# A change to a kernel

A Trainium2 kernel in Tile. Each change is traced through the code before it is run; then its result is given, and at the end why.

## The inputs

From the reference program:

~~~python
D_MODEL = 1024
BATCH = 1
SEQ = 512
DEPTH = 2
HEAD_DIM = 64
SWA_Q_HEADS = 8
SWA_KV_HEADS = 2
WINDOW = 128
BLOCK = 128
DIFF_HEADS = 4
DIFF_QK_DIM = 64
DIFF_V_DIM = 2 * DIFF_QK_DIM
D_FF = ((8 * D_MODEL // 3 + 127) // 128) * 128
CONV_WIDTH = 3
ROPE_THETA = 10000.0
EPS = 1e-6
NEG = -1e30
SWA_Q = SWA_Q_HEADS * HEAD_DIM
SWA_KV = SWA_KV_HEADS * HEAD_DIM
DIFF_Q = DIFF_HEADS * 2 * DIFF_QK_DIM
DIFF_V = DIFF_HEADS * DIFF_V_DIM
IN_COLS = SWA_Q + 2 * SWA_KV + 2 * DIFF_Q + DIFF_V
MIX_WIDTH = SWA_Q + DIFF_V
kernel_name = "hybrid_swa_sink_diffattn_convglu"
_drawn_inputs = setup_inputs
def setup_inputs(seed: int = 0) -> dict:
    key = jax.random.key(seed)
    ks = jax.random.split(key, 20)
    f32 = jnp.float32
    nrm = lambda k, shp, sc: jax.random.normal(k, shp, f32) * sc
    L = DEPTH
    return {
        "x": nrm(ks[0], (BATCH, SEQ, D_MODEL), 1.0),
        "g_attn": 1.0 + nrm(ks[1], (L, D_MODEL), 0.02),
        "w_in": nrm(ks[2], (L, D_MODEL, IN_COLS), D_MODEL ** -0.5),
        "qn_a": 1.0 + nrm(ks[3], (L, HEAD_DIM), 0.02),
        "kn_a": 1.0 + nrm(ks[4], (L, HEAD_DIM), 0.02),
        "sink": nrm(ks[5], (L, SWA_Q_HEADS), 0.5),
        "qn_b": 1.0 + nrm(ks[6], (L, DIFF_QK_DIM), 0.02),
        "kn_b": 1.0 + nrm(ks[7], (L, DIFF_QK_DIM), 0.02),
        "lq1": nrm(ks[8], (L, DIFF_QK_DIM), 0.1),
        "lk1": nrm(ks[9], (L, DIFF_QK_DIM), 0.1),
        "lq2": nrm(ks[10], (L, DIFF_QK_DIM), 0.1),
        "lk2": nrm(ks[11], (L, DIFF_QK_DIM), 0.1),
        "subln": 1.0 + nrm(ks[12], (L, DIFF_V_DIM), 0.02),
        "w_out": nrm(ks[13], (L, MIX_WIDTH, D_MODEL), MIX_WIDTH ** -0.5),
        "g_ffn": 1.0 + nrm(ks[14], (L, D_MODEL), 0.02),
        "w_up": nrm(ks[15], (L, D_MODEL, 2 * D_FF), D_MODEL ** -0.5),
        "conv_w": nrm(ks[16], (L, CONV_WIDTH, D_FF), CONV_WIDTH ** -0.5),
        "conv_b": nrm(ks[17], (L, D_FF), 0.02),
        "w_down": nrm(ks[18], (L, D_FF, D_MODEL), D_FF ** -0.5),
    }
def setup_inputs(seed=0):
    import zlib
    import numpy as np
    out = dict(_drawn_inputs(seed))
    spreads = {}
    factors = {'qn_a': 8.0,
     'kn_a': 8.0,
     'sink': 8.0,
     'qn_b': 4.513,
     'kn_b': 4.176,
     'lq1': 4.022,
     'lk2': 3.483,
     'subln': 4.042,
     'g_ffn': 3.007,
     'conv_b': 4.45}
    for name, (base, spread) in spreads.items():
        noise = np.random.default_rng([zlib.crc32(name.encode()), seed]).standard_normal(out[name].shape)
        drawn = base * np.exp(spread * noise) if base else spread * noise
        out[name] = __import__('jax').numpy.asarray(drawn.astype(out[name].dtype))
    for name, factor in factors.items():
        out[name] = (out[name] * factor).astype(out[name].dtype)
    return out
~~~

## The kernel

This version passes the check below. Parts that the changes do not touch are left out, as marked.

~~~python
import math
from contextlib import ExitStack
import numpy as np
import concourse.bass as bass
import concourse.tile as tile
from concourse import mybir
from concourse._compat import with_exitstack
F32 = mybir.dt.float32
F32R = mybir.dt.float32r
AF = mybir.ActivationFunctionType
ALU = mybir.AluOpType
AX = mybir.AxisListType.X
P = 128
S = 512
D = 1024
NK = D // P
NT = S // P
DEPTH = 2
HD = 64
D_FF = 2816
NF = D_FF // P
EPS = 1e-6
NEG = -1e30
FF_PARTS = ((0, 12), (12, 22))
CHUNKS = ("akv", "aq0", "aq1", "bv0", "bq0", "bk0", "bv1", "bq1", "bk1")
CW = 256
ATT = 92.0
AHEAD = 3
LAG = 2
RP = 7
YP = 3
SMP = 12
EARLY_IN = 4
FIRST_SQ = 4
N_COL = NK + NK + 3 * NF + NF + 1
N_ROW = 4 * HD + 8 + 4 * HD
# ... lines 37 to 53 left out
):
    nc = tc.nc
    PSUM = bass.MemoryType.PSUM
    const = ctx.enter_context(tc.tile_pool(name="const", bufs=1))
    sb = ctx.enter_context(tc.tile_pool(name="sb", bufs=1))
    ps = ctx.enter_context(tc.tile_pool(name="ps", bufs=1, space=PSUM))
    def pair(name):
        return sb.tile([P, 2, S], F32R, tag="pair", bufs=8, name=name)
    def keep(name):
        return sb.tile([P, 2, S], F32R, tag="keep", bufs=10, name=name)
    def hid(name, part):
        return sb.tile([P, S], F32R, tag=f"hid{part}", bufs=NK, name=name)
    def prob(name):
        return sb.tile([P, S], F32R, tag="prob", bufs=6, name=name)
    def tmp(name, n=S):
        return sb.tile([P, n], F32, tag="tmp", bufs=7, name=name)
    def rp(name):
        return sb.tile([P, CW], F32, tag="rp", bufs=RP, name=name)
    def yp(name):
        return sb.tile([P, CW], F32, tag="yp", bufs=YP, name=name)
    def small(name, n):
        return sb.tile([P, n], F32, tag="small", bufs=28, name=name)
    def smp(name, n):
        return sb.tile([P, n], F32, tag="smp", bufs=SMP, name=name)
    def mm(name):
        return ps.tile([P, S], F32, tag="mm", bufs=2, name=name)
    def at(name):
        return ps.tile([P, S], F32, tag="at", bufs=4, name=name)
    def accum(name):
        return ps.tile([P, S], F32, tag="acc", bufs=1, name=name)
    def tq(name):
        return ps.tile([P, S], F32, tag="tq", bufs=1, name=name)
    cyc = {"i": 0}
    def wide(name):
        cyc["i"] += 1
        return (mm, at, at)[cyc["i"] % 3](name)
    def run(gen):
        for _ in gen:
            pass
    def chain(*gens):
        for g in gens:
            yield from g
    def weave(*tracks):
        live = [[g, total, 0.0, None] for g, total in tracks]
        while live:
            free = [v for v in live if v[3] is None or v[3]()]
            tr = min(free, key=lambda v: v[2] / v[1])
            try:
                step = next(tr[0])
                tr[3] = step if callable(step) else None
                if tr[3] is None:
                    tr[2] += step
            except StopIteration:
                live.remove(tr)
    x_sb = [const.tile([P, S], F32, name=f"x{k}") for k in range(NK)]
    x_v = xT.rearrange("(k p) s -> p k s", p=P)
    out_v = out.rearrange("(k p) s -> p k s", p=P)
    ident = const.tile([P, P], F32, name="ident")
    cols = const.tile([P, DEPTH, N_COL], F32, name="cols")
    rope_sb = const.tile([P, 2, NT, HD], F32, name="rope_sb")
    mask_sb = const.tile([P, 3 * P], F32, name="mask_sb")
    ones = const.tile([P, 1], F32, name="ones")
    nhalf = const.tile([P, 1], F32, name="nhalf")
# ... lines 117 to 132 left out
        for pi, (f0, f1) in enumerate(FF_PARTS):
# ... lines 134 to 141 left out
    def emit_unit():
        i = state["emitted"]
        src, (k, n), kind = units[i]
        raw = sb.tile([P, k, n], F32, tag="wr", bufs=2, name=f"wr{i}")
        hi = sb.tile([P, k, n], F32R, tag="wh", bufs=3, name=f"wh{i}")
        lo = sb.tile([P, k, n], F32R, tag="wl", bufs=3, name=f"wl{i}")
# ... lines 148 to 154 left out
    def next_unit():
        while state["emitted"] < min(len(units), state["used"] + 1 + AHEAD):
            emit_unit()
        u = ready[state["used"]]
        state["used"] += 1
        return u
    def mm3(acc, a, b, start, stop):
        nc.tensor.matmul(acc, lhsT=a[0], rhs=b[0], start=start, stop=False)
        nc.tensor.matmul(acc, lhsT=a[0], rhs=b[1], start=False, stop=False)
        nc.tensor.matmul(acc, lhsT=a[1], rhs=b[0], start=False, stop=stop)
    class Norm:
        def __init__(self, l, base, name):
            self.l, self.base, self.name = l, base, name
            self.first = l == 0 and base == 0
            self.x = []
            self.hi = [None] * NK
            self.lo = [None] * NK
            self.part = [sb.tile([P, S], F32, tag="sum", bufs=1, name=f"{name}_sum")]
        def add(self, k, x):
            g = cols[:, self.l, self.base + k:self.base + k + 1]
            self.hi[k] = hid(f"{self.name}_h{k}", 0)
            self.lo[k] = hid(f"{self.name}_l{k}", 1)
            nc.scalar.activation(self.hi[k], x, AF.Copy, scale=g)
            nc.vector.scalar_tensor_tensor(out=self.lo[k], in0=x, scalar=g, in1=self.hi[k],
                                           op0=ALU.mult, op1=ALU.subtract)
            self.x.append(x)
        def square(self, k):
            if self.first and k == FIRST_SQ:
                self.part.append(tmp(f"{self.name}_sum2"))
            sq = self.part[-1] if k == 0 or self.first and k == FIRST_SQ else tmp(f"{self.name}_q{k}")
            if self.first and k < FIRST_SQ:
                nc.gpsimd.tensor_tensor(out=sq, in0=self.x[k], in1=self.x[k], op=ALU.mult)
            else:
                nc.scalar.activation(sq, self.x[k], AF.Square)
            if sq is not self.part[-1]:
                eng = nc.vector if self.first and k >= FIRST_SQ else nc.gpsimd
                eng.tensor_tensor(out=self.part[-1], in0=self.part[-1], in1=sq, op=ALU.add)
# ... lines 192 to 203 left out
    def rsqrt(o, i):
        nc.gpsimd.tensor_tensor(out=o, in0=i, in1=nhalf.broadcast_to([P, i.shape[1]]), op=ALU.pow)
    def split_out(hi, lo, src):
        nc.scalar.copy(hi, src)
        nc.vector.tensor_tensor(out=lo, in0=src, in1=hi, op=ALU.subtract)
    warm = const.tile([P, 1], F32, name="warm")
    nc.scalar.activation(warm, ones, AF.Copy, scale=ones)
# ... lines 211 to 225 left out
    for l in range(depth):
        lam_init = 0.8 - 0.6 * math.exp(-0.3 * l)
        rows = sb.tile([P, N_ROW], F32, tag="rows", bufs=1, name=f"rows{l}")
        nc.sync.dma_start(rows, row_par[l:l + 1, :].partition_broadcast(P))
        tabs = [None] * 4
        def make_tabs(which):
            for i in which:
                tabs[i] = sb.tile([P, 2, NT, HD], F32, tag=f"tab{i}", bufs=1, name=f"tab{l}_{i}")
# ... lines 234 to 244 left out
        sink = rows[:, 256:264]
        nsink = sb.tile([P, 8], F32, tag="nsink", bufs=2, name=f"nsink{l}")
# ... lines 247 to 255 left out
        nlam = sb.tile([P, 1], F32, tag="nlam", bufs=2, name=f"nlam{l}")
# ... lines 257 to 261 left out
        h_in = norm
        def project(name, done, alloc):
            w = [next_unit(), next_unit()]
            for t in range(NT):
                bank = alloc(f"pj{l}_{name}_{t}")
                for k in range(NK):
                    mm3(bank[:, :CW],
                        (h_in.hi[k][:, t * P:(t + 1) * P], h_in.lo[k][:, t * P:(t + 1) * P]),
                        (w[k // 4][0][:, k % 4, :], w[k // 4][1][:, k % 4, :]), k == 0, k == NK - 1)
                    if k % 4 == 3:
                        if k == NK - 1:
                            done(bank, t)
                        yield 1.3
        def qk_out(bank, t, n, tab, dst, nm, rq):
            nh = n // HD
            nm = f"{nm}{l}_{t}"
            if n == P:
                raw = bank
            else:
                raw = rp(f"raw_{nm}")
                nc.scalar.activation(raw, bank[:, :n], AF.Copy, scale=r_tok[:, t:t + 1])
            sq = rp(f"sq_{nm}")[:, :n]
            nc.scalar.activation(sq, raw, AF.Square)
            ss = smp(f"ss_{nm}", nh)
            nc.vector.tensor_reduce(out=ss, in_=sq.rearrange("p (h d) -> p h d", d=HD), axis=AX, op=ALU.add)
            sv = smp(f"sv_{nm}", nh)
            rv = raw.rearrange("p (h d) -> p h d", d=HD)
            if rq is None:
                nc.vector.tensor_scalar(out=sv, in0=ss, scalar1=1.0 / HD, scalar2=EPS, op0=ALU.mult, op1=ALU.add)
                rs = smp(f"rs_{nm}", nh)
                rsqrt(rs, sv)
                nc.vector.tensor_tensor(out=rv, in0=rv, in1=rs.unsqueeze(2).broadcast_to([P, nh, HD]), op=ALU.mult)
            else:
                nc.vector.tensor_scalar(out=sv, in0=ss, scalar1=EPS * HD, scalar2=None, op0=ALU.add)
                rsqrt(rq, sv)
            tb = sq
            sv_ = tab[:, 1, t].rearrange("p (two d) -> p two d", two=2).unsqueeze(1).broadcast_to([P, nh, 2, 32])
            (nc.vector if nm[1] == "a" else nc.gpsimd).tensor_tensor(out=tb.rearrange("p (h two d) -> p h two d", two=2, d=32),
                                    in0=raw.rearrange("p (h two d) -> p h two d", two=2, d=32)[:, :, ::-1, :],
                                    in1=sv_, op=ALU.mult)
            cv = tab[:, 0, t].unsqueeze(1).broadcast_to([P, nh, HD])
            nc.gpsimd.tensor_tensor(out=rv, in0=rv, in1=cv, op=ALU.mult)
            nc.gpsimd.tensor_tensor(out=raw, in0=raw, in1=tb, op=ALU.add)
            tr = tq(f"tr_{nm}")
            nb = n // P
            for b in range(nb):
                nc.tensor.transpose(tr[:, b * P:(b + 1) * P], raw[:, b * P:(b + 1) * P], ident)
            split_out(dst[0][:, :, t * P:(t + 1) * P] if nb > 1 else dst[0][:, t * P:(t + 1) * P],
                      dst[1][:, :, t * P:(t + 1) * P] if nb > 1 else dst[1][:, t * P:(t + 1) * P],
                      tr[:, :n].rearrange("p (b q) -> p b q", q=P) if nb > 1 else tr[:, :n])
        def v_out(src, hi, lo, t):
            nc.scalar.activation(hi, src, AF.Copy, scale=r_tok[:, t:t + 1])
            nc.vector.scalar_tensor_tensor(out=lo, in0=src, scalar=r_tok[:, t:t + 1], in1=hi,
                                           op0=ALU.mult, op1=ALU.subtract)
        ka_t, va_t = keep(f"ka{l}"), keep(f"va{l}")
        ka = (ka_t[:, 0], ka_t[:, 1])
        va = (va_t[:, 0], va_t[:, 1])
        def akv_done(bank, t):
            raw = rp(f"raw_kv{l}_{t}")
            nc.scalar.activation(raw, bank[:, :CW], AF.Copy, scale=r_tok[:, t:t + 1])
            split_out(va[0][:, t * P:(t + 1) * P], va[1][:, t * P:(t + 1) * P], raw[:, P:])
            qk_out(raw[:, :P], t, P, tabs[1], ka, "ka", None)
        run(project("akv", akv_done, at))
        rqa = sb.tile([P, NT, 4, 2], F32, tag="rqa", bufs=1, name=f"rqa{l}")
        rqb = sb.tile([P, NT, 4, 2], F32, tag="rqb", bufs=1, name=f"rqb{l}")
        qa = [(pair(f"qah{l}_{i}"), pair(f"qal{l}_{i}")) for i in range(2)]
        def proj_a(i, alloc):
            yield from project(f"aq{i}", lambda bank, t: qk_out(
                bank, t, CW, tabs[0], qa[i], f"qa{i}", rqa[:, t, 2 * i:2 * i + 2, :].rearrange("p a b -> p (a b)")), alloc)
        qk = {}
        banks = iter((mm, mm, at, at, at, at, mm, mm))
        run(proj_a(0, lambda name: next(banks)(name)))
        run(proj_a(1, lambda name: next(banks)(name)))
        y_hi = [None] * 8
        y_lo = [None] * 8
        ya = [(keep(f"yh{l}_{i}"), keep(f"yl{l}_{i}")) for i in range(2)]
        for i in range(4):
            y_hi[i], y_lo[i] = ya[i // 2][0][:, i % 2], ya[i // 2][1][:, i % 2]
        def a_scores(ip, qb):
            kb0, kb1 = max(qb - 1, 0), min(qb + 2, NT)
            n = (kb1 - kb0) * P
            m0 = (kb0 - qb + 1) * P
            nm = f"a{l}_{ip}_{qb}"
            q, k = qa[ip], ka
            mx = small(f"mx_{nm}", 4)
            so = []
            for i in range(2):
                sc = [at(f"sc_{nm}_{i}_{g}") for g in range(2)]
                for j, (u, v) in enumerate(((0, 0), (0, 1), (1, 0))):
                    for g in range(2):
                        rs = slice(g * HD, (g + 1) * HD)
                        nc.tensor.matmul(sc[g][:, :n], lhsT=q[u][rs, i, qb * P:(qb + 1) * P],
                                         rhs=k[v][rs, kb0 * P:kb1 * P], start=j == 0, stop=j == 2)
                for g in range(2):
                    s = tmp(f"so_{nm}_{i}_{g}")
                    nc.vector.tensor_tensor_reduce(out=s[:, :n], in0=sc[g][:, :n], in1=mask_sb[:, m0:m0 + n],
                                                   op0=ALU.add, op1=ALU.max, scale=1.0, scalar=-3.0e38,
                                                   accum_out=mx[:, 2 * i + g:2 * i + g + 1])
                    so.append(s)
                yield 1.0
            by_g = lambda v: v.rearrange("p (g i) -> p i g", g=2)[:, 2 * ip:2 * ip + 2, :]
            pairs = lambda v: v.rearrange("p (i g) -> p i g", g=2)
            rq = rqa[:, qb, 2 * ip:2 * ip + 2, :]
            ngm = small(f"ng_{nm}", 4)
            nc.vector.tensor_tensor(out=pairs(mx), in0=pairs(mx), in1=rq, op=ALU.mult)
            nc.vector.scalar_tensor_tensor(out=pairs(ngm), in0=pairs(mx), scalar=-1.0, in1=by_g(nsink),
                                           op0=ALU.mult, op1=ALU.min)
            dn = small(f"dn_{nm}", 4)
            nc.vector.tensor_tensor(out=pairs(dn), in0=pairs(ngm), in1=by_g(sink), op=ALU.add)
            es = small(f"es_{nm}", 4)
            nc.scalar.activation(es, dn, AF.Exp)
            ls = small(f"ls_{nm}", 4)
            for i in range(4):
                nc.scalar.activation(so[i][:, :n], so[i][:, :n], AF.Exp, bias=ngm[:, i:i + 1],
                                     scale=rqa[:, qb, 2 * ip + i // 2, i % 2:i % 2 + 1],
                                     accum_out=ls[:, i:i + 1])
            nc.vector.tensor_tensor(out=ls, in0=ls, in1=es, op=ALU.add)
            rl = small(f"rl_{nm}", 4)
            nc.vector.reciprocal(rl, ls)
            for i in range(4):
                nc.vector.tensor_scalar(out=so[i][:, :n], in0=so[i][:, :n], scalar1=rl[:, i:i + 1], scalar2=None,
                                        op0=ALU.mult)
            a_so[ip, qb] = so
        def a_values(ip, qb):
            kb0, kb1 = max(qb - 1, 0), min(qb + 2, NT)
            nkb = kb1 - kb0
            nm = f"a{l}_{ip}_{qb}"
            so = a_so.pop((ip, qb))
            pv = accum(f"pv_{nm}")
            pb = []
            for b in range(nkb):
                tr = at(f"pt_{nm}_{b}")
                for g in range(2):
                    for i in range(2):
                        o = (2 * g + i) * P
                        nc.tensor.transpose(tr[:, o:o + P], so[2 * i + g][:, b * P:(b + 1) * P], ident)
                ph = prob(f"ph_{nm}_{b}")
                pl = prob(f"pl_{nm}_{b}")
                split_out(ph, pl, tr)
                pb.append((ph, pl))
                yield 0.5
            for b in range(nkb):
                kb = kb0 + b
                mm3(pv, (va[0][:, kb * P:(kb + 1) * P], va[1][:, kb * P:(kb + 1) * P]), pb[b],
                    b == 0, b == nkb - 1)
                yield 0.65
            for g in range(2):
                rs = slice(g * HD, (g + 1) * HD)
                o = slice(qb * P, (qb + 1) * P)
                split_out(ya[ip][0][rs, :, o], ya[ip][1][rs, :, o],
                          pv[rs, g * 2 * P:(g + 1) * 2 * P].rearrange("p (a q) -> p a q", q=P))
        a_so = {}
        vb = {}
        def bv_done(half, bank, t):
            if t % 2 == 0:
                v = keep(f"vb{l}_{half}_{t}")
                vb[half, t // 2] = (v[:, 0], v[:, 1])
            o = slice(t % 2 * CW, t % 2 * CW + CW)
            v_out(bank[:, :CW], vb[half, t // 2][0][:, o], vb[half, t // 2][1][:, o], t)
        b_st = {}
        def b_scores(half, qb, j):
            h = 2 * half + j
            if j == 0:
                b_st[half, qb] = small(f"bl{l}_{half}_{qb}", 4)
            lsum = b_st[half, qb]
            nm = f"b{l}_{h}_{qb}"
            mx = small(f"mx_{nm}", 2)
            rq = rqb[:, qb, h, :]
            q, k = qk[half]
            e = []
            sc = [at(f"sc_{nm}_{c}") for c in range(2)]
            for i, (u, v) in enumerate(((0, 0), (0, 1), (1, 0))):
                for c in range(2):
                    rs = slice(c * HD, (c + 1) * HD)
                    nc.tensor.matmul(sc[c], lhsT=q[u][rs, j, qb * P:(qb + 1) * P], rhs=k[v][rs, j, :],
                                     start=i == 0, stop=i == 2)
            for c in range(2):
                nc.vector.tensor_reduce(out=mx[:, c:c + 1], in_=sc[c], axis=AX, op=ALU.max)
            nc.vector.scalar_tensor_tensor(out=mx, in0=mx, scalar=-1.0, in1=rq, op0=ALU.mult, op1=ALU.mult)
            for c in range(2):
                e.append(tmp(f"e_{nm}_{c}"))
                nc.scalar.activation(e[c], sc[c], AF.Exp, bias=mx[:, c:c + 1], scale=rq[:, c:c + 1],
                                     accum_out=lsum[:, 2 * j + c:2 * j + c + 1])
                yield 0.65
            rl = small(f"rl_{nm}", 1)
            nc.vector.reciprocal(rl, lsum[:, 2 * j + 1:2 * j + 2])
            al = small(f"al_{nm}", 1)
            nc.vector.tensor_scalar(out=al, in0=lsum[:, 2 * j:2 * j + 1], scalar1=rl, scalar2=nlam,
                                    op0=ALU.mult, op1=ALU.mult)
            nc.vector.scalar_tensor_tensor(out=e[0], in0=e[1], scalar=al, in1=e[0], op0=ALU.mult, op1=ALU.add)
            b_st[half, qb, j] = e[0]
        def b_values(half, qb, j):
# ... lines 454 to 459 left out
            tr = (mm if half and j else at)(f"wt_{nm}")
            for b in range(NT):
                nc.tensor.transpose(tr[:, b * P:(b + 1) * P], w[:, b * P:(b + 1) * P], ident)
            wh, wl = prob(f"wth_{nm}"), prob(f"wtl_{nm}")
            split_out(wh, wl, tr)
            yield 0.5
            for first in (True, False):
                for b in range(NT):
                    vh, vl = (v[:, b % 2 * CW + j * P:b % 2 * CW + j * P + P] for v in vb[half, b // 2])
                    o = slice(b * P, (b + 1) * P)
                    if first:
                        nc.tensor.matmul(yb[:, j * P:(j + 1) * P], lhsT=wh[:, o], rhs=vh, start=b == 0, stop=False)
                        nc.tensor.matmul(yb[:, j * P:(j + 1) * P], lhsT=wh[:, o], rhs=vl, start=False, stop=False)
                    else:
                        nc.tensor.matmul(yb[:, j * P:(j + 1) * P], lhsT=wl[:, o], rhs=vh, start=False, stop=b == NT - 1)
            yield 1.3
        def b_norm(half, qb):
            nm = f"yb{l}_{half}_{qb}"
            yb = b_st.pop((half, qb, "acc"))[:, :2 * P]
            lsum = b_st.pop((half, qb)).rearrange("p (t c) -> p t c", c=2)[:, :, 0]
            le = small(f"le_{nm}", 2)
            nc.vector.scalar_tensor_tensor(out=le, in0=lsum, scalar=EPS / (1.0 - lam_init) ** 2, in1=lsum,
                                           op0=ALU.mult, op1=ALU.mult)
            y = yp(f"y_{nm}")
            nc.scalar.copy(y, yb)
            sq = yp(f"sq_{nm}")
            nc.scalar.activation(sq, y, AF.Square)
            ss = small(f"ss_{nm}", 2)
            nc.vector.tensor_reduce(out=ss, in_=sq.rearrange("p (t d) -> p t d", d=P), axis=AX, op=ALU.add)
            g2 = (1.0 - lam_init) ** 2
            nc.vector.scalar_tensor_tensor(out=ss, in0=ss, scalar=1.0 / (P * g2), in1=le, op0=ALU.mult, op1=ALU.add)
            rr = small(f"rr_{nm}", 2)
            rsqrt(rr, ss)
            yv = y.rearrange("p (t d) -> p t d", d=P)
            nc.vector.tensor_tensor(out=yv, in0=yv, in1=rr.unsqueeze(2).broadcast_to([P, 2, P]), op=ALU.mult)
            yield 0.1
            tr = tq(f"tr_{nm}")
            for j in range(2):
                nc.tensor.transpose(tr[:, j * P:(j + 1) * P], y[:, j * P:(j + 1) * P], ident)
            if qb == 0:
                yh, yl = keep(f"yh{l}_b{half}"), keep(f"yl{l}_b{half}")
                b_st[half, "y"] = (yh, yl)
                for j in range(2):
                    y_hi[4 + 2 * half + j], y_lo[4 + 2 * half + j] = yh[:, j], yl[:, j]
            yh, yl = (v[:, :, qb * P:(qb + 1) * P] for v in b_st[half, "y"])
            trv = tr[:, :2 * P].rearrange("p (a q) -> p a q", q=P)
            sg = cols[:, l, c3:c3 + 1]
            nc.scalar.activation(yh, trv, AF.Copy, scale=sg)
            nc.vector.scalar_tensor_tensor(out=yl, in0=trv, scalar=sg, in1=yh, op0=ALU.mult, op1=ALU.subtract)
            b_st["yb", half, qb] = True
            yield 0.25
        def attend():
            seq = [("a", qb, ip) for ip in range(2) for qb in range(NT)]
            seq += [(half, qb, j) for half in range(2) for qb in range(NT) for j in range(2)]
            waiting, norms = [], []
            def values():
                kind, qb, j = waiting.pop(0)
                if kind == "a":
                    yield from a_values(j, qb)
                    if (qb, j) == (NT - 1, 1):
                        b_st["ya"] = True
                else:
                    yield from b_values(kind, qb, j)
                    while norms:
                        yield from norms.pop(0)
                    if j == 1:
                        norms.append(b_norm(kind, qb))
                        yield next(norms[0])
            for kind, qb, j in seq:
                if kind == "a":
                    yield from a_scores(j, qb)
                else:
                    if (qb, j) == (0, 0):
                        yield lambda: ("done", kind) in qk
                    yield from b_scores(kind, qb, j)
                waiting.append((kind, qb, j))
                while len(waiting) > (1 if kind == "a" else LAG):
                    yield from values()
            while waiting:
                yield from values()
            while norms:
                yield from norms.pop(0)
        def proj_b(half):
            qk[half] = ((pair(f"bqh{l}_{half}"), pair(f"bql{l}_{half}")), (pair(f"bkh{l}_{half}"), pair(f"bkl{l}_{half}")))
            yield from project(f"bv{half}", lambda bank, t: bv_done(half, bank, t), mm)
            yield from project(f"bq{half}", lambda bank, t: qk_out(
                bank, t, CW, tabs[2], qk[half][0], f"bq{half}",
                rqb[:, t, 2 * half:2 * half + 2, :].rearrange("p a b -> p (a b)")), mm)
            yield from project(f"bk{half}", lambda bank, t: qk_out(
                bank, t, CW, tabs[3], qk[half][1], f"bk{half}", None), mm)
            qk["done", half] = True
        norm = Norm(l, c0, f"nf{l}")
        def out_pass(p, alloc):
            k0, nk = ((0, 4), (4, 2))[p]
            yield lambda: ("ya" if p == 0 else ("yb", 0, NT - 1)) in b_st
            for d in range(NK):
                if d * nk % 8 == 0:
                    w = next_unit()
                acc = alloc(f"wo{l}_{p}_{d}")
                for k in range(nk):
                    kk = d * nk % 8 + k
                    mm3(acc, (w[0][:, kk, :], w[1][:, kk, :]), (y_hi[k0 + k], y_lo[k0 + k]), k == 0, k == nk - 1)
                    if k % 2:
                        yield 1.3
                nc.vector.tensor_tensor(out=x_sb[d], in0=x_sb[d], in1=acc, op=ALU.add)
        def out_last(half, w, alloc):
            yield lambda: ("yb", 1, 2 * half + 1) in b_st
            o = slice(half * CW, (half + 1) * CW)
            for d in range(NK):
                acc = alloc(f"wo{l}_2_{half}_{d}")[:, :CW]
                wh, wl = w[d // 4]
                for i, (a, y) in enumerate(((wh, y_hi), (wl, y_hi), (wh, y_lo))):
                    for k in range(2):
                        nc.tensor.matmul(acc, lhsT=a[:, 2 * d % 8 + k, :], rhs=y[6 + k][:, o],
                                         start=i + k == 0, stop=i + k == 3)
                nc.vector.tensor_tensor(out=x_sb[d][:, o], in0=x_sb[d][:, o], in1=acc, op=ALU.add)
                yield 0.65
                if half:
                    norm.add(d, x_sb[d])
                    if d > 1:
                        norm.square(d - 2)
        w_last = []
        def out_tail():
            yield lambda: ("yb", 1, 1) in b_st
            w_last.extend([next_unit(), next_unit()])
            yield from out_last(0, w_last, mm)
        weave((attend(), ATT),
              (chain(proj_b(0), proj_b(1), out_pass(0, mm), out_pass(1, mm), out_tail()), 98.6))
        run(out_last(1, w_last, wide))
        norm.square(NK - 2)
        norm.square(NK - 1)
# ... lines 591 to 600 left out
        for pi, (f0, f1) in enumerate(FF_PARTS):
            act = []
            for f in range(f0, f1):
# ... lines 604 to 617 left out
                nc.vector.scalar_tensor_tensor(out=cv, in0=g[:, 0:S], scalar=cw[0], in1=cv, op0=ALU.mult, op1=ALU.add)
                nc.vector.scalar_tensor_tensor(out=cv, in0=g[:, 2:S + 2], scalar=cw[2], in1=cv, op0=ALU.mult, op1=ALU.add)
                nc.scalar.activation(cv, cv, AF.Silu)
                nc.gpsimd.tensor_tensor(out=cv, in0=cv, in1=rb, op=ALU.mult)
                nc.vector.tensor_tensor(out=cv, in0=cv, in1=acc[1], op=ALU.mult)
                a = (pair if f % 2 else keep)(f"act{l}_{f}")
                split_out(a[:, 0], a[:, 1], cv)
                act.append((a[:, 0], a[:, 1]))
            last = pi == len(FF_PARTS) - 1
            for d in range(NK):
# ... lines 628 to 645 left out
def _lay_out(inp):
    a = {k: np.asarray(v) for k, v in inp.items()}
    L = DEPTH
# ... lines 649 to 652 left out
    qb0, kb0, vb0 = 768, 1280, 1792
# ... lines 654 to 668 left out
    for i, (f0, f1) in enumerate(FF_PARTS):
# ... lines 670 to 681 left out
    tab = np.stack([np.concatenate([c, c], 1), np.concatenate([-s, s], 1)]).astype(np.float32)
    tab = np.ascontiguousarray(tab.reshape(2, NT, P, HD).transpose(2, 0, 1, 3))
# ... lines 684 to 689 left out
def _build(nc, arrays, depth=DEPTH):
    ap = {n: nc.dram_tensor(n, v.shape, F32, kind="ExternalInput").ap() for n, v in arrays.items()}
    out = nc.dram_tensor("outT", (D, S), F32, kind="ExternalOutput").ap()
    with tile.TileContext(nc, schedule_with_timeline_sim=True) as tc:
        kernel_body(
            tc, ap["xT"], ap["w_in"], ap["w_out0"], ap["w_out1"], ap["w_up"],
            tuple(ap[f"w_down{i}"] for i in range(len(FF_PARTS))), ap["col_par"], ap["row_par"],
            ap["rope"], ap["mask"], ap["ident"], out, depth)
def kernel(**inputs):
    import concourse.bacc as bacc
    from concourse.bass_utils import run_bass_kernel_spmd
    arrays = {**_lay_out(inputs), **_shape_constants()}
    nc = bacc.Bacc("TRN2", target_bir_lowering=False, num_devices=1)
    _build(nc, arrays)
    r = run_bass_kernel_spmd(nc, [arrays], core_ids=[0])
    return np.ascontiguousarray(r.results[0]["outT"].T)[None]
~~~

## The check

Each version is built for the chip and then run in the instruction-level simulator with its race detector on. The run must end, and the outputs must be finite and agree with the reference within bounds. A version can fail by a data race, a semaphore race, a deadlock, NaN or inf, wrong values, a read of memory that it has not written, or a refusal by the build. The simulator fills memory that was never written with NaN and refuses most reads of bytes that still belong to an earlier tile. Tile gives a tile its slot at its first write; tiles of one tag take their slots in the order in which the code first writes them, while other ready work may be reordered; a deadlock over slots is found when the kernel is built.

## Change 1, to the kernel above

~~~diff
--- before.py
+++ after.py
@@ -24,10 +24,11 @@
 FF_PARTS = ((0, 12), (12, 22))
 CHUNKS = ("akv", "aq0", "aq1", "bv0", "bq0", "bk0", "bv1", "bq1", "bk1")
 CW = 256
-ATT = 92.0
+ATT = 73.0
+REST = 107.0
 AHEAD = 3
 LAG = 2
-RP = 7
+RP = 4
 YP = 3
 SMP = 12
 EARLY_IN = 4
@@ -57,10 +58,14 @@
     const = ctx.enter_context(tc.tile_pool(name="const", bufs=1))
     sb = ctx.enter_context(tc.tile_pool(name="sb", bufs=1))
     ps = ctx.enter_context(tc.tile_pool(name="ps", bufs=1, space=PSUM))
-    def pair(name):
-        return sb.tile([P, 2, S], F32R, tag="pair", bufs=8, name=name)
-    def keep(name):
-        return sb.tile([P, 2, S], F32R, tag="keep", bufs=10, name=name)
+    def blk(name, dtype=F32R):
+        return sb.tile([P, 2, S], dtype, tag="blk", bufs=10, name=name)
+    def kset(name):
+        return sb.tile([P, 4, S], F32R, tag="kk", bufs=3, name=name)
+    def rd(name):
+        return sb.tile([P, 2 * CW], F32, tag="rd", bufs=2, name=name)
+    def qd(name):
+        return sb.tile([P, S], F32R, tag="qd", bufs=4, name=name)
     def hid(name, part):
         return sb.tile([P, S], F32R, tag=f"hid{part}", bufs=NK, name=name)
     def prob(name):
@@ -272,13 +277,11 @@
                         if k == NK - 1:
                             done(bank, t)
                         yield 1.3
-        def qk_out(bank, t, n, tab, dst, nm, rq):
+        def normed(bank, t, raw, tab, nm, rq, twice=None):
+            n = raw.shape[1]
             nh = n // HD
             nm = f"{nm}{l}_{t}"
-            if n == P:
-                raw = bank
-            else:
-                raw = rp(f"raw_{nm}")
+            if bank is not None:
                 nc.scalar.activation(raw, bank[:, :n], AF.Copy, scale=r_tok[:, t:t + 1])
             sq = rp(f"sq_{nm}")[:, :n]
             nc.scalar.activation(sq, raw, AF.Square)
@@ -301,140 +304,159 @@
                                     in1=sv_, op=ALU.mult)
             cv = tab[:, 0, t].unsqueeze(1).broadcast_to([P, nh, HD])
             nc.gpsimd.tensor_tensor(out=rv, in0=rv, in1=cv, op=ALU.mult)
-            nc.gpsimd.tensor_tensor(out=raw, in0=raw, in1=tb, op=ALU.add)
+            if twice is None:
+                nc.gpsimd.tensor_tensor(out=raw, in0=raw, in1=tb, op=ALU.add)
+            else:
+                both = lambda v: v.rearrange("p (h d) -> p h d", d=HD).unsqueeze(2).broadcast_to([P, nh, 2, HD])
+                nc.gpsimd.tensor_tensor(out=twice.rearrange("p (h u d) -> p h u d", u=2, d=HD), in0=both(raw),
+                                        in1=both(tb), op=ALU.add)
+        def k_twice(bank, t, raw, tab, nm, hi, lo):
+            nh = raw.shape[1] // HD
+            tw = rd(f"tw_{nm}{l}_{t}")[:, :nh * P]
+            normed(bank, t, raw, tab, nm, None, tw)
+            tr = tq(f"tr_{nm}{l}_{t}")
+            for h in range(nh):
+                nc.tensor.transpose(tr[:, h * P:(h + 1) * P], tw[:, h * P:(h + 1) * P], ident)
+            split_out(hi[:, :, t * P:(t + 1) * P], lo[:, :, t * P:(t + 1) * P],
+                      tr[:, :nh * P].rearrange("p (h q) -> p h q", q=P))
+        def q_stack(pairs, nm):
             tr = tq(f"tr_{nm}")
-            nb = n // P
-            for b in range(nb):
-                nc.tensor.transpose(tr[:, b * P:(b + 1) * P], raw[:, b * P:(b + 1) * P], ident)
-            split_out(dst[0][:, :, t * P:(t + 1) * P] if nb > 1 else dst[0][:, t * P:(t + 1) * P],
-                      dst[1][:, :, t * P:(t + 1) * P] if nb > 1 else dst[1][:, t * P:(t + 1) * P],
-                      tr[:, :n].rearrange("p (b q) -> p b q", q=P) if nb > 1 else tr[:, :n])
+            for i, q in enumerate(pairs):
+                nc.tensor.transpose(tr[:, i * P:(i + 1) * P], q, ident)
+            trv = tr[:, :2 * P].rearrange("p (i q) -> p i q", q=P)
+            st = qd(f"q_{nm}").rearrange("p (i c q) -> p i c q", c=2, q=P)
+            for c in range(2):
+                a, o = slice(c * HD, (c + 1) * HD), slice((1 - c) * HD, (2 - c) * HD)
+                nc.scalar.copy(st[a, :, c], trv[a])
+                nc.vector.tensor_tensor(out=st[o, :, c], in0=trv[a], in1=st[a, :, c], op=ALU.subtract)
+            return st
         def v_out(src, hi, lo, t):
             nc.scalar.activation(hi, src, AF.Copy, scale=r_tok[:, t:t + 1])
             nc.vector.scalar_tensor_tensor(out=lo, in0=src, scalar=r_tok[:, t:t + 1], in1=hi,
                                            op0=ALU.mult, op1=ALU.subtract)
-        ka_t, va_t = keep(f"ka{l}"), keep(f"va{l}")
-        ka = (ka_t[:, 0], ka_t[:, 1])
-        va = (va_t[:, 0], va_t[:, 1])
+        ka = kset(f"ka{l}")
+        va = blk(f"va{l}").rearrange("p a s -> p (a s)").rearrange("p (t x e) -> p t x e", t=NT, e=HD)
         def akv_done(bank, t):
             raw = rp(f"raw_kv{l}_{t}")
             nc.scalar.activation(raw, bank[:, :CW], AF.Copy, scale=r_tok[:, t:t + 1])
-            split_out(va[0][:, t * P:(t + 1) * P], va[1][:, t * P:(t + 1) * P], raw[:, P:])
-            qk_out(raw[:, :P], t, P, tabs[1], ka, "ka", None)
+            split_out(va[:, t, 0:4:3, :], va[:, t, 1:3, :], raw[:, P:].rearrange("p (g e) -> p g e", e=HD))
+            k_twice(None, t, raw[:, :P], tabs[1], "ka", ka[:, 0:2], ka[:, 2:4])
         run(project("akv", akv_done, at))
         rqa = sb.tile([P, NT, 4, 2], F32, tag="rqa", bufs=1, name=f"rqa{l}")
         rqb = sb.tile([P, NT, 4, 2], F32, tag="rqb", bufs=1, name=f"rqb{l}")
-        qa = [(pair(f"qah{l}_{i}"), pair(f"qal{l}_{i}")) for i in range(2)]
+        def q_tile(name):
+            return blk(name, F32).rearrange("p a s -> p (a s)").rearrange("p (t c) -> p t c", t=NT)
+        qa = [q_tile(f"qa{l}_{i}") for i in range(2)]
         def proj_a(i, alloc):
-            yield from project(f"aq{i}", lambda bank, t: qk_out(
-                bank, t, CW, tabs[0], qa[i], f"qa{i}", rqa[:, t, 2 * i:2 * i + 2, :].rearrange("p a b -> p (a b)")), alloc)
+            yield from project(f"aq{i}", lambda bank, t: normed(
+                bank, t, qa[i][:, t], tabs[0], f"qa{i}",
+                rqa[:, t, 2 * i:2 * i + 2, :].rearrange("p a b -> p (a b)")), alloc)
         qk = {}
         banks = iter((mm, mm, at, at, at, at, mm, mm))
         run(proj_a(0, lambda name: next(banks)(name)))
         run(proj_a(1, lambda name: next(banks)(name)))
         y_hi = [None] * 8
         y_lo = [None] * 8
-        ya = [(keep(f"yh{l}_{i}"), keep(f"yl{l}_{i}")) for i in range(2)]
+        ya = [(blk(f"yh{l}_{i}"), blk(f"yl{l}_{i}")) for i in range(2)]
         for i in range(4):
             y_hi[i], y_lo[i] = ya[i // 2][0][:, i % 2], ya[i // 2][1][:, i % 2]
-        def a_scores(ip, qb):
+        def a_scores(g, qb):
             kb0, kb1 = max(qb - 1, 0), min(qb + 2, NT)
             n = (kb1 - kb0) * P
             m0 = (kb0 - qb + 1) * P
-            nm = f"a{l}_{ip}_{qb}"
-            q, k = qa[ip], ka
+            nm = f"a{l}_{g}_{qb}"
+            if g == 0:
+                a_q[qb] = [q_stack([qa[i][:, qb, :P], qa[i][:, qb, P:]], f"{nm}_{i}") for i in range(2)]
+                yield 0.45
             mx = small(f"mx_{nm}", 4)
             so = []
-            for i in range(2):
-                sc = [at(f"sc_{nm}_{i}_{g}") for g in range(2)]
-                for j, (u, v) in enumerate(((0, 0), (0, 1), (1, 0))):
-                    for g in range(2):
-                        rs = slice(g * HD, (g + 1) * HD)
-                        nc.tensor.matmul(sc[g][:, :n], lhsT=q[u][rs, i, qb * P:(qb + 1) * P],
-                                         rhs=k[v][rs, kb0 * P:kb1 * P], start=j == 0, stop=j == 2)
-                for g in range(2):
-                    s = tmp(f"so_{nm}_{i}_{g}")
-                    nc.vector.tensor_tensor_reduce(out=s[:, :n], in0=sc[g][:, :n], in1=mask_sb[:, m0:m0 + n],
-                                                   op0=ALU.add, op1=ALU.max, scale=1.0, scalar=-3.0e38,
-                                                   accum_out=mx[:, 2 * i + g:2 * i + g + 1])
-                    so.append(s)
-                yield 1.0
-            by_g = lambda v: v.rearrange("p (g i) -> p i g", g=2)[:, 2 * ip:2 * ip + 2, :]
-            pairs = lambda v: v.rearrange("p (i g) -> p i g", g=2)
-            rq = rqa[:, qb, 2 * ip:2 * ip + 2, :]
+            for i in range(4):
+                sc = at(f"sc_{nm}_{i}")
+                for u in range(2):
+                    nc.tensor.matmul(sc[:, :n], lhsT=a_q[qb][i // 2][:, i % 2, g], rhs=ka[:, 2 * u + g, kb0 * P:kb1 * P],
+                                     start=u == 0, stop=u == 1)
+                s = tmp(f"so_{nm}_{i}")
+                nc.vector.tensor_tensor_reduce(out=s[:, :n], in0=sc[:, :n], in1=mask_sb[:, m0:m0 + n],
+                                               op0=ALU.add, op1=ALU.max, scale=1.0, scalar=-3.0e38,
+                                               accum_out=mx[:, i:i + 1])
+                so.append(s)
+                yield 0.3
+            rq = rqa[:, qb, :, g]
             ngm = small(f"ng_{nm}", 4)
-            nc.vector.tensor_tensor(out=pairs(mx), in0=pairs(mx), in1=rq, op=ALU.mult)
-            nc.vector.scalar_tensor_tensor(out=pairs(ngm), in0=pairs(mx), scalar=-1.0, in1=by_g(nsink),
+            nc.vector.tensor_tensor(out=mx, in0=mx, in1=rq, op=ALU.mult)
+            nc.vector.scalar_tensor_tensor(out=ngm, in0=mx, scalar=-1.0, in1=nsink[:, 4 * g:4 * g + 4],
                                            op0=ALU.mult, op1=ALU.min)
             dn = small(f"dn_{nm}", 4)
-            nc.vector.tensor_tensor(out=pairs(dn), in0=pairs(ngm), in1=by_g(sink), op=ALU.add)
+            nc.vector.tensor_tensor(out=dn, in0=ngm, in1=sink[:, 4 * g:4 * g + 4], op=ALU.add)
             es = small(f"es_{nm}", 4)
             nc.scalar.activation(es, dn, AF.Exp)
             ls = small(f"ls_{nm}", 4)
             for i in range(4):
                 nc.scalar.activation(so[i][:, :n], so[i][:, :n], AF.Exp, bias=ngm[:, i:i + 1],
-                                     scale=rqa[:, qb, 2 * ip + i // 2, i % 2:i % 2 + 1],
-                                     accum_out=ls[:, i:i + 1])
+                                     scale=rqa[:, qb, i, g:g + 1], accum_out=ls[:, i:i + 1])
             nc.vector.tensor_tensor(out=ls, in0=ls, in1=es, op=ALU.add)
             rl = small(f"rl_{nm}", 4)
             nc.vector.reciprocal(rl, ls)
             for i in range(4):
                 nc.vector.tensor_scalar(out=so[i][:, :n], in0=so[i][:, :n], scalar1=rl[:, i:i + 1], scalar2=None,
                                         op0=ALU.mult)
-            a_so[ip, qb] = so
-        def a_values(ip, qb):
+            a_so[g, qb] = so
+        def a_values(g, qb):
             kb0, kb1 = max(qb - 1, 0), min(qb + 2, NT)
             nkb = kb1 - kb0
-            nm = f"a{l}_{ip}_{qb}"
-            so = a_so.pop((ip, qb))
+            nm = f"a{l}_{g}_{qb}"
+            so = a_so.pop((g, qb))
             pv = accum(f"pv_{nm}")
             pb = []
             for b in range(nkb):
                 tr = at(f"pt_{nm}_{b}")
-                for g in range(2):
-                    for i in range(2):
-                        o = (2 * g + i) * P
-                        nc.tensor.transpose(tr[:, o:o + P], so[2 * i + g][:, b * P:(b + 1) * P], ident)
+                for i in range(4):
+                    nc.tensor.transpose(tr[:, i * P:(i + 1) * P], so[i][:, b * P:(b + 1) * P], ident)
                 ph = prob(f"ph_{nm}_{b}")
                 pl = prob(f"pl_{nm}_{b}")
                 split_out(ph, pl, tr)
                 pb.append((ph, pl))
-                yield 0.5
+                yield 0.45
             for b in range(nkb):
-                kb = kb0 + b
-                mm3(pv, (va[0][:, kb * P:(kb + 1) * P], va[1][:, kb * P:(kb + 1) * P]), pb[b],
-                    b == 0, b == nkb - 1)
-                yield 0.65
-            for g in range(2):
-                rs = slice(g * HD, (g + 1) * HD)
+                v = va[:, kb0 + b, 2 * g:2 * g + 2, :].rearrange("p x e -> p (x e)")
+                for p in pb[b]:
+                    nc.tensor.matmul(pv, lhsT=v, rhs=p, start=b == 0 and p is pb[b][0],
+                                     stop=b == nkb - 1 and p is pb[b][1])
+                yield 0.46
+            rs, ro = slice(g * HD, (g + 1) * HD), slice((1 - g) * HD, (2 - g) * HD)
+            y = tmp(f"y_{nm}")
+            nc.scalar.copy(y[rs, :S], pv[ro])
+            nc.vector.tensor_tensor(out=y[rs, :S], in0=pv[rs], in1=y[rs, :S], op=ALU.add)
+            for ip in range(2):
                 o = slice(qb * P, (qb + 1) * P)
                 split_out(ya[ip][0][rs, :, o], ya[ip][1][rs, :, o],
-                          pv[rs, g * 2 * P:(g + 1) * 2 * P].rearrange("p (a q) -> p a q", q=P))
-        a_so = {}
+                          y[rs, 2 * ip * P:(2 * ip + 2) * P].rearrange("p (a q) -> p a q", q=P))
+        a_so, a_q = {}, {}
         vb = {}
         def bv_done(half, bank, t):
             if t % 2 == 0:
-                v = keep(f"vb{l}_{half}_{t}")
-                vb[half, t // 2] = (v[:, 0], v[:, 1])
-            o = slice(t % 2 * CW, t % 2 * CW + CW)
-            v_out(bank[:, :CW], vb[half, t // 2][0][:, o], vb[half, t // 2][1][:, o], t)
+                vb[half, t // 2] = blk(f"vb{l}_{half}_{t}").rearrange("p a s -> p (a s)").rearrange(
+                    "p (t j u e) -> p t j u e", t=2, j=2, u=2)
+            v = vb[half, t // 2][:, t % 2]
+            v_out(bank[:, :CW].rearrange("p (j e) -> p j e", j=2), v[:, :, 0, :], v[:, :, 1, :], t)
         b_st = {}
         def b_scores(half, qb, j):
             h = 2 * half + j
+            q, k = qk[half]
             if j == 0:
                 b_st[half, qb] = small(f"bl{l}_{half}_{qb}", 4)
+                b_st[half, qb, "q"] = q_stack([q[:, qb, :P], q[:, qb, P:]], f"b{l}_{half}_{qb}")
+                yield 0.22
             lsum = b_st[half, qb]
             nm = f"b{l}_{h}_{qb}"
             mx = small(f"mx_{nm}", 2)
             rq = rqb[:, qb, h, :]
-            q, k = qk[half]
             e = []
             sc = [at(f"sc_{nm}_{c}") for c in range(2)]
-            for i, (u, v) in enumerate(((0, 0), (0, 1), (1, 0))):
-                for c in range(2):
-                    rs = slice(c * HD, (c + 1) * HD)
-                    nc.tensor.matmul(sc[c], lhsT=q[u][rs, j, qb * P:(qb + 1) * P], rhs=k[v][rs, j, :],
-                                     start=i == 0, stop=i == 2)
+            for c in range(2):
+                for u in range(2):
+                    nc.tensor.matmul(sc[c], lhsT=b_st[half, qb, "q"][:, j, c], rhs=k[u][:, 2 * j + c, :],
+                                     start=u == 0, stop=u == 1)
             for c in range(2):
                 nc.vector.tensor_reduce(out=mx[:, c:c + 1], in_=sc[c], axis=AX, op=ALU.max)
             nc.vector.scalar_tensor_tensor(out=mx, in0=mx, scalar=-1.0, in1=rq, op0=ALU.mult, op1=ALU.mult)
@@ -442,7 +464,7 @@
                 e.append(tmp(f"e_{nm}_{c}"))
                 nc.scalar.activation(e[c], sc[c], AF.Exp, bias=mx[:, c:c + 1], scale=rq[:, c:c + 1],
                                      accum_out=lsum[:, 2 * j + c:2 * j + c + 1])
-                yield 0.65
+                yield 0.46
             rl = small(f"rl_{nm}", 1)
             nc.vector.reciprocal(rl, lsum[:, 2 * j + 1:2 * j + 2])
             al = small(f"al_{nm}", 1)
@@ -462,26 +484,24 @@
                 nc.tensor.transpose(tr[:, b * P:(b + 1) * P], w[:, b * P:(b + 1) * P], ident)
             wh, wl = prob(f"wth_{nm}"), prob(f"wtl_{nm}")
             split_out(wh, wl, tr)
-            yield 0.5
-            for first in (True, False):
+            yield 0.45
+            for w, u in ((wh, 2), (wl, 1)):
                 for b in range(NT):
-                    vh, vl = (v[:, b % 2 * CW + j * P:b % 2 * CW + j * P + P] for v in vb[half, b // 2])
-                    o = slice(b * P, (b + 1) * P)
-                    if first:
-                        nc.tensor.matmul(yb[:, j * P:(j + 1) * P], lhsT=wh[:, o], rhs=vh, start=b == 0, stop=False)
-                        nc.tensor.matmul(yb[:, j * P:(j + 1) * P], lhsT=wh[:, o], rhs=vl, start=False, stop=False)
-                    else:
-                        nc.tensor.matmul(yb[:, j * P:(j + 1) * P], lhsT=wl[:, o], rhs=vh, start=False, stop=b == NT - 1)
-            yield 1.3
+                    v = vb[half, b // 2][:, b % 2, j, :u, :].rearrange("p u e -> p (u e)")
+                    nc.tensor.matmul(yb[:, 2 * j * P:(2 * j + u) * P], lhsT=w[:, b * P:(b + 1) * P], rhs=v,
+                                     start=u == 2 and b == 0, stop=u == 1 and b == NT - 1)
+            yield 0.92
         def b_norm(half, qb):
             nm = f"yb{l}_{half}_{qb}"
-            yb = b_st.pop((half, qb, "acc"))[:, :2 * P]
+            yb = b_st.pop((half, qb, "acc")).rearrange("p (j u e) -> p j u e", j=2, u=2)
             lsum = b_st.pop((half, qb)).rearrange("p (t c) -> p t c", c=2)[:, :, 0]
             le = small(f"le_{nm}", 2)
             nc.vector.scalar_tensor_tensor(out=le, in0=lsum, scalar=EPS / (1.0 - lam_init) ** 2, in1=lsum,
                                            op0=ALU.mult, op1=ALU.mult)
             y = yp(f"y_{nm}")
-            nc.scalar.copy(y, yb)
+            yv = y.rearrange("p (t d) -> p t d", d=P)
+            nc.scalar.copy(yv, yb[:, :, 0, :])
+            nc.vector.tensor_tensor(out=yv, in0=yb[:, :, 1, :], in1=yv, op=ALU.add)
             sq = yp(f"sq_{nm}")
             nc.scalar.activation(sq, y, AF.Square)
             ss = small(f"ss_{nm}", 2)
@@ -490,14 +510,13 @@
             nc.vector.scalar_tensor_tensor(out=ss, in0=ss, scalar=1.0 / (P * g2), in1=le, op0=ALU.mult, op1=ALU.add)
             rr = small(f"rr_{nm}", 2)
             rsqrt(rr, ss)
-            yv = y.rearrange("p (t d) -> p t d", d=P)
             nc.vector.tensor_tensor(out=yv, in0=yv, in1=rr.unsqueeze(2).broadcast_to([P, 2, P]), op=ALU.mult)
             yield 0.1
             tr = tq(f"tr_{nm}")
             for j in range(2):
                 nc.tensor.transpose(tr[:, j * P:(j + 1) * P], y[:, j * P:(j + 1) * P], ident)
             if qb == 0:
-                yh, yl = keep(f"yh{l}_b{half}"), keep(f"yl{l}_b{half}")
+                yh, yl = blk(f"yh{l}_b{half}"), blk(f"yl{l}_b{half}")
                 b_st[half, "y"] = (yh, yl)
                 for j in range(2):
                     y_hi[4 + 2 * half + j], y_lo[4 + 2 * half + j] = yh[:, j], yl[:, j]
@@ -509,7 +528,7 @@
             b_st["yb", half, qb] = True
             yield 0.25
         def attend():
-            seq = [("a", qb, ip) for ip in range(2) for qb in range(NT)]
+            seq = [("a", qb, g) for qb in range(NT) for g in range(2)]
             seq += [(half, qb, j) for half in range(2) for qb in range(NT) for j in range(2)]
             waiting, norms = [], []
             def values():
@@ -540,13 +559,13 @@
             while norms:
                 yield from norms.pop(0)
         def proj_b(half):
-            qk[half] = ((pair(f"bqh{l}_{half}"), pair(f"bql{l}_{half}")), (pair(f"bkh{l}_{half}"), pair(f"bkl{l}_{half}")))
+            qk[half] = (q_tile(f"bq{l}_{half}"), (kset(f"bkh{l}_{half}"), kset(f"bkl{l}_{half}")))
             yield from project(f"bv{half}", lambda bank, t: bv_done(half, bank, t), mm)
-            yield from project(f"bq{half}", lambda bank, t: qk_out(
-                bank, t, CW, tabs[2], qk[half][0], f"bq{half}",
+            yield from project(f"bq{half}", lambda bank, t: normed(
+                bank, t, qk[half][0][:, t], tabs[2], f"bq{half}",
                 rqb[:, t, 2 * half:2 * half + 2, :].rearrange("p a b -> p (a b)")), mm)
-            yield from project(f"bk{half}", lambda bank, t: qk_out(
-                bank, t, CW, tabs[3], qk[half][1], f"bk{half}", None), mm)
+            yield from project(f"bk{half}", lambda bank, t: k_twice(
+                bank, t, rp(f"raw_bk{half}{l}_{t}"), tabs[3], f"bk{half}", *qk[half][1]), mm)
             qk["done", half] = True
         norm = Norm(l, c0, f"nf{l}")
         def out_pass(p, alloc):
@@ -584,7 +603,7 @@
             w_last.extend([next_unit(), next_unit()])
             yield from out_last(0, w_last, mm)
         weave((attend(), ATT),
-              (chain(proj_b(0), proj_b(1), out_pass(0, mm), out_pass(1, mm), out_tail()), 98.6))
+              (chain(proj_b(0), proj_b(1), out_pass(0, mm), out_pass(1, mm), out_tail()), REST))
         run(out_last(1, w_last, wide))
         norm.square(NK - 2)
         norm.square(NK - 1)
@@ -620,7 +639,13 @@
                 nc.scalar.activation(cv, cv, AF.Silu)
                 nc.gpsimd.tensor_tensor(out=cv, in0=cv, in1=rb, op=ALU.mult)
                 nc.vector.tensor_tensor(out=cv, in0=cv, in1=acc[1], op=ALU.mult)
-                a = (pair if f % 2 else keep)(f"act{l}_{f}")
+                if f - f0 < 10:
+                    a = blk(f"act{l}_{f}")
+                elif f - f0 == 10:
+                    last_act = kset(f"act{l}_{f}")
+                    a = last_act[:, 0:2]
+                else:
+                    a = last_act[:, 2:4]
                 split_out(a[:, 0], a[:, 1], cv)
                 act.append((a[:, 0], a[:, 1]))
             last = pi == len(FF_PARTS) - 1
~~~

### Trace

1. Hunks in order.
   - Constants: `ATT` 73.0, `REST` 107.0, `RP` 4.
   - Pools: `pair` (8 × 4 KiB) and `keep` (10 × 4 KiB) become `blk` (10 × 4 KiB), `kk` (3 × 8 KiB), `rd` (2 × 2 KiB) and `qd` (4 × 2 KiB).
   - `qk_out` splits into `normed`, `k_twice` and `q_stack`. The last two use PSUM tag `tq` (one slot).
   - `ka` moves to `kk`; `va`, both `qa`, `ya`, `vb`, `bq` and `yb` halves move to `blk`.
   - `a_scores`/`a_values` go by key head `g`, with two matmuls per score bank and a `pv` fold through `tmp`.
   - `b_scores`, `b_values` and `b_norm` use stacked q and wide v.
   - `seq`, `proj_b`, the weave weight and the FFN `act` tiles change.

2. Space. The removed tags and the old `rp` held 32768 + 40960 + 7168 = 80896 bytes. The new ones hold 40960 + 24576 + 4096 + 8192 + 4096 = 81920, so growth is 1024 bytes per partition. The visible tags sum to roughly 212.5 thousand bytes if every weight unit is 4 KiB. The Trainium skill's SBUF page gives about 208 KiB usable, 212992 bytes. Unit shapes and some tiles are left out, so the total cannot be formed; it stays an open risk.

3. Stacked score arithmetic. `q_stack` puts head c's high part on partitions `a` and its low part on `o`. For c=0, rows 0:64 hold hi and rows 64:128 hold lo. `k_twice` duplicates each head over 128 rows, so `u=0` gives (qh+ql)·kh and `u=1` gives (qh+ql)·kl. These are the old three products plus a tiny fourth. In A, `ka[:, 2 * u + g]` picks hi at 0:2 and lo at 2:4, as written by `akv_done`. Values match.

4. `va` layout. `va[:, t, 0:4:3, :]` receives hi at x=0 and 3, and lo at x=1 and 2. For g=0, x 0:2 is hi, lo, so `pv` rows 0:64 are hi and 64:128 are lo. For g=1, x 2:4 is lo, hi, so rows 64:128 are hi. The fold copies `pv[ro]` to `y[rs]` and adds `pv[rs]`, which is right for both. Its start partitions are 0 or 64, and the add has one PSUM input and one SBUF input, both legal.

5. `yb` accumulation. The wide high pass has `start=u == 2 and b == 0` and covers 256 columns. The low pass adds to the first 128 of them. j=1 starts in the other 256 columns after j=0 is complete, so clearing the bank's written-bits there costs nothing. `b_norm` adds the two parts. The values are right.

6. Slots of `kk`. In order of first write the tiles are `ka`, `bkh_0`, `bkl_0`, `bkh_1`, `bkl_1`. Three slots hold the first three. `bkh_1` can take `ka`'s slot once A's scores are over. `bkl_1` needs `bkh_0`'s slot, whose last reader is `b_scores(0, 3, 1)` through `rhs=k[u][:, 2 * j + c, :]`. Does anything that `b_scores(0, 3, *)` needs come behind the write of `bkl_1`?

7. Position of bk1 in the weave. Each `project` yields 4 × 2 × 1.3 = 10.4. `proj_b(0)` costs 31.2, and bv1 and bq1 bring the total to 52.0. bk1's t=0 `done` runs after one more 1.3, at 53.3. The fraction is 53.3/107 = 0.498.

8. Position of half 0 in the weave. A scores cost 4 × (0.45 + 1.2 + 1.2) = 11.4. A values cost 2 × 10 blocks × 0.91 = 18.2, and 1.82 of that is still pending when B begins. B therefore starts at 27.78, fraction 0.381; its condition `("done", 0)` was met at 31.2/107 = 0.292. Before `q_stack` of qb=3, attend adds 1.82, then three qb of scores at 0.22 + 4 × 0.46 = 2.06 each (6.18), then four values at 1.37 (5.48), and 0.45 of norms. The total is 41.71, fraction 0.571.

9. Could the left-out lines of `b_values` add yields that change this? They could only raise attend's cost and place that `q_stack` later by fraction, unless weights differ. More cost means a larger fraction, so the order bk1 (0.498) before q_stack of qb=3 (0.571) holds. As a cross-check, the old printed yields sum to 39 + 52.4 = 91.4 against 92, so no large yield is hidden.

10. The single `tq` slot. At 0.498 `k_twice` for bk1, t=0 runs `tr = tq(...)`, its transposes, and then `split_out(hi..., lo..., tr...)`. The hi copy can proceed. The lo subtraction is the first write of `bkl_1` and waits for `bkh_0`. Because that subtraction reads `tr`, `tq` stays held. `q_stack` for (0, qb=3) comes later in the code and first writes the next `tq` tiles, so it waits. `b_scores(0, 3, 0)` needs its result `b_st[half, qb, "q"]`. The cycle is therefore: `bkl_1` → `bkh_0` release → `b_scores(0,3,*)` → `q_stack` → `tq` → the subtraction that writes `bkl_1`.

11. Could reordering of ready work break it? Tiles of one tag are first written in code order, so neither `q_stack` can pass `tr_bk1` in `tq` nor can another tile free a `kk` slot. `bkl_0` is also read until the same last score. No other `kk` tile is free.

12. Same question for `blk`. Tiles in order: `va`, two `qa`, two `vb0`, four `ya`, `bq0` fill ten. `vb1_0`, `vb1_2` (37.7/107 = 0.352) and `bq1` (42.9/107 = 0.401) are written before any half-0 norm and take the slots of `va`, `qa0` and `qa1`. Then `yh_b0` is tile 14. The ten slots are `ya` ×4, `vb0` ×2, `bq0`, `vb1` ×2 and `bq1`. `ya` is freed only by `out_pass(0, mm)`, after proj_b(1), and the half-0 tiles only by the remaining half-0 attention. That attention needs `tq`, which `b_norm(0, 0)`'s `tr` holds until `yh` and `yl` are written. This is a second blocked chain with the same nature. In the old pools, `ka` and `va` were released to `yb0`, and `pair` gave both `bk1` tiles the `qa` slots, so neither chain existed.

13. Remaining places. In the FFN, ten `blk` tiles and one `kset` cover the 12 tiles of part 0 and the 10 of part 1, with indices in range. `qd` needs two stacks per A block and one per B block, and four slots suffice. `rd` is released after its transposes.

14. Weighing. Arithmetic and operand shapes hold. The two slot cycles in steps 10 and 12 follow from printed counts and weave weights on every schedule. The open rival is a space refusal, which cannot be totalled. The forecast is that the build finds a deadlock over slots, met at `bkl` of half 1 and the `tq` slot.

Verdict before the run: it deadlocks (chance of passing: 8 in 100).

### Result

The version deadlocked.

~~~text
DeadlockException: Deadlock detected!
Tile tr_b0_0_2_2374 (needed by I-2375, InstMatmult from kernel.py::325) is waiting for a slot of tag 'tq' of pool 'ps' (bufs=1); all of that tag's slots are held by tr_bk10_0_2353.
Tile bkl0_1_1723 (needed by I-2359, InstTensorTensor from kernel.py::213) is waiting for a slot of tag 'kk' of pool 'sb' (bufs=3); all of that tag's slots are held by bkh0_0_759, bkh0_1_1722, bkl0_0_760.
Tile tw_bk10_3_2595 (needed by I-2608, InstTensorTensor from kernel.py::311) is waiting for a slot of tag 'rd' of pool 'sb' (bufs=2); all of that tag's slots are held by tw_bk10_1_2437, tw_bk10_2_2513.
Tile wh25_3040 (needed by I-3043, InstTensorCopy from kernel.py::156) is waiting for a slot of tag 'wh' of pool 'sb' (bufs=3); all of that tag's slots are held by wh22_2738, wh23_2848, wh24_2957.
Tile wr27_3281 (needed by I-3284, InstDMACopy from kernel.py::153) is waiting for a slot of tag 'wr' of pool 'sb' (bufs=2); all of that tag's slots are held by wr25_3039, wr26_3155.
If the tiles on a line above must be live at the same time, raise bufs= for their tag or give some of them another tag.
  line 728, in kernel: _build(nc, arrays)
  line 718, in _build: with tile.TileContext(nc, schedule_with_timeline_sim=True) as tc:
~~~

## Trying a fix

Step 10 found this fault: `tr_b0_0_2` waits for `tq`, held by `tr_bk10_0`, while `bkl0_1` lacks a `kk` slot (bufs=3). The repair must order half 1's k projection behind half 0's last scores and also close step 12's `blk` shortage, within the space.

~~~diff
--- before.py
+++ after.py
@@ -60,11 +60,11 @@
     ps = ctx.enter_context(tc.tile_pool(name="ps", bufs=1, space=PSUM))
     def blk(name, dtype=F32R):
-        return sb.tile([P, 2, S], dtype, tag="blk", bufs=10, name=name)
+        return sb.tile([P, 2, S], dtype, tag="blk", bufs=11, name=name)
     def kset(name):
         return sb.tile([P, 4, S], F32R, tag="kk", bufs=3, name=name)
     def rd(name):
-        return sb.tile([P, 2 * CW], F32, tag="rd", bufs=2, name=name)
+        return sb.tile([P, 2 * CW], F32, tag="rd", bufs=1, name=name)
     def qd(name):
-        return sb.tile([P, S], F32R, tag="qd", bufs=4, name=name)
+        return sb.tile([P, S], F32R, tag="qd", bufs=2, name=name)
     def hid(name, part):
         return sb.tile([P, S], F32R, tag=f"hid{part}", bufs=NK, name=name)
@@ -562,4 +562,6 @@
             qk[half] = (q_tile(f"bq{l}_{half}"), (kset(f"bkh{l}_{half}"), kset(f"bkl{l}_{half}")))
             yield from project(f"bv{half}", lambda bank, t: bv_done(half, bank, t), mm)
+            if half:
+                yield lambda: (0, NT - 1, 1) in b_st
             yield from project(f"bq{half}", lambda bank, t: normed(
                 bank, t, qk[half][0][:, t], tabs[2], f"bq{half}",
~~~

After the gate, `bq1` inherits `bq0`'s slot and `bkl1` a half-0 k slot, whose readers are already emitted. Eleven `blk` slots hold `ya` ×4, `vb1` ×2, `bq1` and both `yb` pairs. One `rd` and two `qd` slots only wait on earlier code, and the five changed pools total 79872 bytes against 80896 in the passing version. A hidden user or another cycle remains the risk, a modest one. Chance of passing: 83 in 100.

The patched version passed the check.

The run confirms that the gate and the new counts build and give right values in the simulator; the patched version was not run on a chip. No run tested a hunk alone, so the need for an eleventh `blk` slot is unproven. The patch removes the reported slot cycle, but its gate also holds bq1 back, which that cycle does not call for, and puts both projections behind half 0's last scores in the code. That order is not the only repair: with a fourth `kk` slot, 8192 bytes, `bkl1` could take `ka`'s slot. By step 2's rough sum it would need space freed elsewhere.

## Why change 1 failed

The deciding rule, from the check's text, is that a tile gets its slot at its first write, in code order within a tag. A copy out of one-slot `tq` must therefore never wait for the slot of a tile whose last reader needs a later `tq` tile. In the earlier passing kernel `pair` had eight slots, so half 1's q and k tiles took the four `qa` slots and waited for none of half 0's.

On a chip. The build stops while the instructions are being ordered, so no program exists and nothing reaches a chip.

The trace in hindsight. The forecast was right. Steps 6 and 10 decided it.

Step 10 is false in "`q_stack` for (0, qb=3) comes later in the code and first writes the next `tq` tiles": qb=2 is blocked first. By printed yields its `q_stack` comes at about 36.56/73 = 0.501, just after bk1's 0.498.

Step 12's "a second blocked chain", and with it step 14's "two slot cycles", is not borne out. The message has no `blk` line, but that alone proves little: the `tq` tile of `b_norm(0, 0)` comes after `tr_b0_0_2` in the code, so the writes of `yh` and `yl` were never reached. The held `wh22` to `wh24` likely follow 18 projection units and four `out_pass(0)` units, so that pass had likely run out of order and freed `ya`. The patched version, with eleven slots, does not test ten.

Step 13's four `qd` slots are not refuted; two pass. The patched version's tags take 79872 bytes, 1024 fewer than the kernel before. Step 9 guessed at `b_values`' left-out lines.

To carry over. When tiles move to a smaller shared tag, list first writes and last reads in code order. Check whether an instruction that must run before a full tag frees a slot waits for a slot of another tag whose last reader needs a later tile of the first tag, and before calling a chain closed check whether ready later work can free the slot.
